# A change to a kernel

A Trainium2 kernel in Tile. Each change is traced through the code before it is run; then its result is given, and at the end why.

## The inputs

From the reference program:

~~~python
D_MODEL = 1024
BATCH = 1
SEQ = 1024
DEPTH = 2
DEC_BATCH = 1
DEC_SEQ = 64
PAST_LEN = 256
CHUNK = 64
HEAD_DIM = 64
A_HEADS = 4
A_BAND_CHUNKS = 8
A_REL_MAX = 128
A_REL_SIZE = (CHUNK - 1) + A_REL_MAX + 1
MLA_HEADS = 4
MLA_Q_RANK = 256
MLA_KV_RANK = 256
MLA_NOPE = 128
MLA_ROPE = 64
MLA_V = 128
SB_HEADS = 4
Q_BLOCK = 128
K_BLOCK = 128
Q_GROUPS = 8
BIG_POS = 2 ** 30
D_FF = 4 * D_MODEL
ROPE_THETA = 10000.0
EPS = 1e-6
NEG = -1e30
A_W = A_HEADS * HEAD_DIM
MLA_W = MLA_HEADS * MLA_V
SB_W = SB_HEADS * HEAD_DIM
MIX_W = A_W + MLA_W + SB_W
IN_COLS = 3 * A_W + MLA_Q_RANK + MLA_KV_RANK + MLA_ROPE + 3 * SB_W
kernel_name = "hybrid_chunkband_mla_stickbreak_stream_step"
_first_inputs = setup_inputs
_narrow_inputs = setup_inputs
~~~

The reference program's inputs, by name, type and shape:

~~~text
x_prompt: float32 [1, 1024, 1024]
x_sample: float32 [1, 64, 1024]
cache_a_k: float32 [2, 1, 256, 4, 64]
cache_a_v: float32 [2, 1, 256, 4, 64]
cache_mla_ckv: float32 [2, 1, 256, 256]
cache_mla_krope: float32 [2, 1, 256, 64]
cache_sb_k: float32 [2, 1, 256, 4, 64]
cache_sb_v: float32 [2, 1, 256, 4, 64]
g_mix: float32 [2, 1024]
w_in: float32 [2, 1024, 2112]
g_cq: float32 [2, 256]
g_ckv: float32 [2, 256]
w_uq: float32 [2, 256, 4, 192]
w_ukv: float32 [2, 256, 4, 256]
a_rel_bias: float32 [2, 4, 192]
g_out_a: float32 [2, 256]
g_out_mla: float32 [2, 512]
g_out_sb: float32 [2, 256]
w_out: float32 [2, 1024, 1024]
g_ffn: float32 [2, 1024]
w_up: float32 [2, 1024, 4096]
w_down: float32 [2, 4096, 1024]
g_final: float32 [1024]
~~~

## The kernel

This version passes the check below. Parts that the changes do not touch are left out, as marked.

~~~python
from contextlib import ExitStack
import numpy as np
import concourse.bass as bass
import concourse.tile as tile
from concourse import mybir
F32 = mybir.dt.float32
F32R = mybir.dt.float32r
BF16 = mybir.dt.bfloat16
AF = mybir.ActivationFunctionType
ALU = mybir.AluOpType
AX = mybir.AxisListType
PSUM = bass.MemoryType.PSUM
DRAM = bass.MemoryType.DRAM
DEPTH = 2
TP = 1024
TS = 64
T = TP + TS
# ... lines 18 to 20 left out
NKT = 11
CH = [(0, 384), (384, 384), (768, 320)]
KCH = [(0, 448), (448, 448), (896, 448)]
# ... lines 24 to 54 stand in the diff
class Kern:
    def __init__(self, tc, a):
        self.tc, self.nc, self.a = tc, tc.nc, a
    def pool(self, es, name, bufs=1, space=None, side="left"):
        kw = {} if space is None else dict(space=space)
        if space is not DRAM:
            kw["reuse_waits"] = "tile"
        if space is None:
            kw["side"] = side
        return es.enter_context(self.tc.tile_pool(name=name, bufs=bufs, **kw))
    def dma(self, out, in_):
        if in_.dtype == F32R:
            out, in_ = out.bitcast(F32), in_.bitcast(F32)
        return self.nc.sync.dma_start(out=out, in_=in_)
    def tt(self, out, a, b, op, eng=None):
# ... lines 70 to 104 stand in the diff
        ps = mm.tile([128, 512], F32, name="mm", tag="mm")[:, :n]
# ... lines 106 to 112 stand in the diff
            for k in range(8):
                hi, lo = at(H, 0, k, o, n), at(H, 1, k, o, n)
                g = self.gains[:, gcol + k:gcol + k + 1]
# ... lines 116 to 122 stand in the diff
            if rT is not None:
                ps = mm.tile([128, 512], F32, name="mm", tag="mm")[:, :6]
                nc.vector.memset(ps, 1.0)
                for i in range(3):
                    w = min(128, n - 128 * i)
                    for j in range(2):
                        nc.tensor.matmul(ps[:w, 2 * i:2 * i + 2], sh[:, j, 128 * i:128 * i + w], self.ones[:, 0:2],
                                         start=j == 0, stop=j == 1)
                self.rstd(rT[:, 6 * c:6 * c + 6], ps, 1024)
        return rs
    def norm_split(self, srcs, n, D, gcol, mm, hi, lo, done=None):
        nc = self.nc
        r = self.nt.tile([128, CW], F32, name="nr", tag="nr")[:, :n]
        self.rfeat(r, self.squares(srcs, n), D, mm)
        for k, x in enumerate(srcs):
            h = self.nt.tile([128, CW], F32, name="nh", tag="nsq", bufs=2)[:, :n]
            nc.vector.scalar_tensor_tensor(h, x, self.gains[:, gcol + k:gcol + k + 1], r, op0=ALU.mult, op1=ALU.mult)
            if hi:
                nc.scalar.copy(hi(k), h)
                self.lo(lo(k), h, hi(k))
            if done:
                done(k, h)
    def mm3(self, ps, whi, wlo, rhs, nk, n, first=True, last=True):
        nc = self.nc
        for k in range(nk):
            nc.tensor.matmul(ps, whi(k), rhs(0, k), start=first and k == 0, stop=False)
# ... lines 149 to 198 stand in the diff
        self.drain(l)
        self.queue.append((u, st))
    def drain(self, l):
        while self.queue:
            u, st = self.queue.pop(0)
            self.output(l, *u, *st)
    def values(self, l, grp):
# ... lines 206 to 211 stand in the diff
        nc, a = self.nc, self.a
        o, n = self.cols(i)
        ps = self.mm.tile([128, 512], F32, name="mm", tag="mm")
# ... lines 215 to 218 left out
        raw = self.vraw()
# ... lines 220 to 233 left out
        sp = self.stg.tile([128, 2 * CW], F32R, name="vsp", tag="split")[:, :512]
        sp = sp.rearrange("p (h l d) -> p h l d", h=4, l=2)
# ... lines 236 to 249 left out
    def krope(self, l):
        nc, a = self.nc, self.a
        hi, lo = self.weight(a["w_kr"][l], 8, 128)
        for (o, n), r in zip(CH, self.rmix):
            ps = self.proj(hi, lo, o, n)
            cs = self.stg.tile([128, CW], F32, name="cs", tag="raw")[:, :n]
            self.dma(cs, a["rope_k"][:, o:o + n])
            y = self.stg.tile([128, CW], F32, name="ky", tag="raw")[:, :n]
            self.tt(y, ps, r[:, :n], ALU.mult)
            self.tt(y, y, cs, ALU.mult, nc.gpsimd)
            nc.scalar.copy(cs[0:64], y[64:128])
            self.tt(y[0:64], y[0:64], cs[0:64], ALU.add)
            m = min(n, TP - o)
            self.dma(a["p_kr"][l, :, o:o + m], y[0:64, :m])
            if m < n:
                self.dma(a["s_kr"][l], y[0:64, m:n])
            sp = self.stg.tile([128, 2, CW], F32R, name="split", tag="split")[:, 0, :n]
            self.stack(sp, y)
# ... lines 268 to 273 stand in the diff
        self.stack(sp, raw)
        self.dma(self.scr["kr"][:, TP:TP + PAST], sp)
    def stack(self, sp, y):
        self.nc.scalar.copy(sp[0:64], y[0:64])
        self.lo(sp[64:128], y[0:64], sp[0:64])
    def Hx(self, j, k, o, n):
        return at(self.H, j, k, o, n)
    def proj(self, hi, lo, o, n):
        ps = self.mm.tile([128, 512], F32, name="mm", tag="mm")[:, :n]
        self.mm3(ps, lambda k: hi[:, k], lambda k: lo[:, k], lambda j, k: self.Hx(j, k, o, n), 8, n)
        return ps
    def ft_tile(self, l, name, t):
        nc, a = self.nc, self.a
        idx = {"qc": 0, "kc": 2, "cq": 4, "ckv": 6, "qa": 8, "ka": 10}[name] + t
        hi, lo = self.early.pop((l, name, t), None) or self.weight(a["w_ft"][l, idx], 8, 128)
        rows = slice(t * 128, t * 128 + 128)
        for (o, n), r in zip(CH, self.rmix):
            ps = self.proj(hi, lo, o, n)
            raw = self.stg.tile([128, CW], F32, name="raw", tag="raw")[:, :n]
            sp = self.stg.tile([128, 2, CW], F32R, name="split", tag="split")
            if name[0] == "q":
                sc = -0.125 if name == "qc" else 0.125
                nc.vector.scalar_tensor_tensor(raw, ps, sc, r[:, :n], op0=ALU.mult, op1=ALU.mult)
# ... lines 297 to 302 stand in the diff
            self.lo(sp[:, 1, :n], raw, sp[:, 0, :n], nc.gpsimd)
            dst = self.scr["k" + name[1]]
            m = min(n, TP - o)
# ... lines 306 to 312 left out
            if m < n:
                self.dma(dst[rows, :, TP + PAST:], sp[:, :, m:n])
                if name == "kc":
# ... lines 316 to 321 stand in the diff
            self.dma(raw, a["c_" + name][l, t])
            nc.scalar.copy(sp[:, 0], raw)
            self.lo(sp[:, 1], raw, sp[:, 0], nc.gpsimd)
            self.dma(self.scr["k" + name[1]][rows, :, TP:TP + PAST], sp)
            if name == "ka":
                self.dma(a["s_ak"][l, t, :, 0:192], raw[:, 64:PAST])
    def latent(self, l, name):
        nc, a = self.nc, self.a
        idx = {"cq": 4, "ckv": 6}[name]
        ws = [self.weight(a["w_ft"][l, idx + t], 8, 128) for t in range(2)]
        for (o, n), r in zip(CH, self.rmix):
            x = self.cp.tile([128, 2, CW], F32, name="lat", tag="P")
            for t in range(2):
                self.tt(x[:, t, :n], self.proj(*ws[t], o, n), r[:, :n], ALU.mult)
            m = min(n, TP - o)
            sp = [self.stg.tile([128, 2, CW], F32R, name="lsp", tag="split") for _ in range(2)]
            def done(k, h):
                dst = self.scr[name][:, k]
                if name == "cq":
                    self.dma(dst[:, :, o:o + n], sp[k][:, :, :n])
                    return
                self.dma(dst[:, :, o:o + m], sp[k][:, :, :m])
                self.dma(a["p_ckv"][l, k, :, o:o + m], h[:, :m])
                if m < n:
                    self.dma(dst[:, :, TP + PAST:], sp[k][:, :, m:n])
                    self.dma(a["s_ckv"][l, k], h[:, m:n])
# ... lines 348 to 353 stand in the diff
        self.qp = self.pool(es, "qp", 3, side="right")
        self.sp = self.pool(es, "sp", 2, side="right")
        self.cp = self.pool(es, "cp", 4, side="right")
# ... lines 357 to 365 stand in the diff
            return self.KV[kind, h]
        s = {"sb": "c", "a": "a"}[kind]
        K = self.kp.tile([128, KT], F32R, name="K", tag="K")
# ... lines 369 to 375 left out
    def load_q(self, name, h, t0, n, Q=None):
        if Q is None:
            Q = self.qp.tile([128, 2, 256], F32R, name="Q", tag="Q")
# ... lines 379 to 381 left out
    def scores(self, l, kind, h, g):
# ... lines 383 to 393 left out
        if kind == "mla":
            K, V = self.mla_kv[h]
            qq = self.sp.tile([128, 2, 2, 256], F32R, name="qq", tag="s")
            Q = self.load_q("qr", h, t0, tn, qq[:, 1])
            qn = qq[:, 0]
            self.dma(qn[:, :, :tn], self.scr["qn"][:, h, :, t0:t0 + tn])
        else:
            K, V = self.head_kv(kind, h)
            Q = self.load_q({"sb": "qc", "a": "qa"}[kind], h, t0, tn)
        P = []
# ... lines 404 to 412 stand in the diff
                sts += [(qn[:, 0, qo:qo + m], Kn[:, 0]), (qn[:, 0, qo:qo + m], Kn[:, 1]),
                        (qn[:, 1, qo:qo + m], Kn[:, 0])]
                K2 = Kr
            else:
                K2 = K
# ... lines 418 to 435 stand in the diff
        nc = self.nc
        items = {}
        for ti, (qo, m, blocks, i) in enumerate(tiles):
            for bi, (j, c, w) in enumerate(blocks):
# ... lines 440 to 449 left out
        packs.append(cur)
        O = self.mm.tile([128, 512], F32, name="O", tag="mm")
        total = sum(len(p) for p in packs)
        done = 0
# ... lines 454 to 460 stand in the diff
                    m = tiles[ti][1]
                    nc.tensor.transpose(tp[:w, cc:cc + m], P[ti][:, bi * 128:bi * 128 + w],
                                        self.cst[:m, C_ID:C_ID + m])
# ... lines 464 to 470 stand in the diff
                out = O[:, qo:qo + n]
                if kind == "mla":
# ... lines 473 to 493 left out
        acc = self.acc[kind == "mla"][r0:r1, t0:t0 + tn]
        if h == 0:
            nc.scalar.activation(acc, ob[r0:r1, :tn], AF.Square)
        else:
            sq = self.op.tile([128, 256], F32, name="osq", tag="oh")[r0:r1, :tn]
            nc.scalar.activation(sq, ob[r0:r1, :tn], AF.Square)
            self.tt(acc, acc, sq, ALU.add, nc.gpsimd)
# ... lines 501 to 525 stand in the diff
        return self.biases[l, h]
    def softmax(self, S, m, W, i, kind, l, h):
        nc = self.nc
        if kind == "a":
# ... lines 530 to 576 stand in the diff
        self.kr = self.p3.tile([128, KT], F32R, name="krs")
        self.dma(self.kr, self.scr["kr"])
        for o, n in ((0, 512), (512, 512), (TP + PAST, TS)):
            self.dma(ckv[:, :, :, o:o + n], self.scr["ckv"][:, :, :, o:o + n])
        raw = self.cp.tile([128, 2, 512], F32, name="cckv", tag="P")[:, :, :PAST]
        self.dma(raw, a["c_ckv"][l])
# ... lines 583 to 592 stand in the diff
            h = 2 * pr + hh
            kn = KN[:, hh]
            for o, n in KCH:
                ps = self.mm.tile([128, 512], F32, name="mm", tag="mm")[:, :n]
                self.mm3(ps, lambda k: uk[0][:, 2 * h + k], lambda k: uk[1][:, 2 * h + k],
# ... lines 598 to 603 stand in the diff
            n = 128 if j < 10 else 64
            o = 128 * j
            ps = self.mm.tile([128, 512], F32, name="mm", tag="mm")[:n, :256]
            for k in range(2):
                st = [ckv[:, k, s, o:o + n] for s in range(2)]
                nc.tensor.matmul(ps, st[0], uv[0][:, 2 * pr + k], start=k == 0, stop=False)
                nc.tensor.matmul(ps, st[0], uv[1][:, 2 * pr + k], start=False, stop=False)
# ... lines 611 to 616 stand in the diff
        self.mm = mm = self.pool(ex, "mm3", 8, PSUM)
        with ExitStack() as es:
            OH = self.hpool_tile("oh")
            opl = self.pool(es, "opl", 2, side="right")
            orp = self.pool(es, "orp", 2, side="right")
            for o, n in CH:
                self.dma(x[:, :, o:o + n], (self.scr["x"] if l else a["x"])[:, :, o:o + n])
                for gi, (k0, k1, accs) in enumerate(((6, 8, self.acc[0][0:64]), (0, 2, self.acc[0][64:128]),
                                                     (2, 6, self.acc[1]))):
                    p0, p1 = ((0, 64), (64, 128), (0, 128))[gi]
                    sh = self.nt.tile([128, 2, CW], F32R, name="nsh", tag="nsh")[p0:p1, :, :n]
# ... lines 628 to 631 left out
                    for k in range(k0, k1):
                        ob = opl.tile([128, CW], F32, name="ol", tag="ol", bufs=4)[:, :n]
                        self.dma(ob, self.scr["o"][:, k, o:o + n])
                        g = G_OUT + 8 * l + k
                        nc.vector.scalar_tensor_tensor(ob, ob, self.gains[:, g:g + 1], r, op0=ALU.mult, op1=ALU.mult)
                        nc.scalar.copy(at(OH, 0, k, o, n), ob)
                        self.lo(at(OH, 1, k, o, n), ob, at(OH, 0, k, o, n), nc.gpsimd)
            self.wx = self.pool(es, "wxo", 1, side="right")
            self.ft_pass(lambda d: a["w_out"][l, d], 8, x, lambda j, k, o, n: at(OH, j, k, o, n), mm)
    def phase3(self, l, last, ex):
# ... lines 642 to 671 stand in the diff
                    self.mm3(ps, lambda k: hi[:, k], lambda k: lo[:, k], lambda j, k: rhs(j, k, o, n), nk, n)
                    self.tt(x[:, d, o:o + n], ps, x[:, d, o:o + n], ALU.add)
# ... lines 674 to 681 left out
    def ffn_block(self, l, b, x, H, rs, up, tp, mm):
        nc, a = self.nc, self.a
        U = []
        for f in range(4):
            hi, lo = self.weight(a["w_up"][l, 4 * b + f], 8, 128)
            pss = [mm.tile([128, 512], F32, name="mm", tag="mm") for _ in CH]
# ... lines 688 to 693 left out
            for ps, r, (o, n) in zip(pss, rs, CH):
                t = tp.tile([128, CW], F32, name="t", tag="t")[:, :n]
                u2 = tp.tile([128, CW], F32, name="u2", tag="u2")[:, :n]
                nc.vector.scalar_tensor_tensor(t, ps[:, :n], 0.0, r[:, :n], op0=ALU.max, op1=ALU.mult)
                nc.scalar.activation(u[:, 0, o:o + n], t, AF.Square)
                self.tt(u2, t, t, ALU.mult, nc.gpsimd)
                self.lo(u[:, 1, o:o + n], u2, u[:, 0, o:o + n])
# ... lines 701 to 707 stand in the diff
            if len(d2s) == 1:
                for d, hi, lo in tiles:
                    pss = [mm.tile([128, 512], F32, name="mm", tag="mm") for _ in CH]
                    self.mm3w(pss, lambda k: hi[:, k], lambda k: lo[:, k], rhs, 4)
# ... lines 712 to 716 left out
                        ps = mm.tile([128, 512], F32, name="mm", tag="mm")[:, :n]
                        self.mm3(ps, lambda k: hi[:, k], lambda k: lo[:, k], lambda j, k: rhs(j, k, o, n), 4, n)
                        self.tt(x[:, d, o:o + n], ps, x[:, d, o:o + n], ALU.add)
    def build(self):
        nc, a, tc = self.nc, self.a, self.tc
        with ExitStack() as es:
            cp = self.pool(es, "const", 1)
# ... lines 724 to 731 stand in the diff
            self.cst = cp.tile([128, C_END], F32, name="cst")
            self.dma(self.cst, a["consts"])
            self.gains = cp.tile([128, G_END], F32, name="gains")
# ... lines 735 to 747 stand in the diff
            self.scr = {}
            for n, s, d in (("x", [128, 8, T], F32), ("o", [128, 8, T], F32),
                            ("qc", [256, 2, T], F32R), ("qa", [256, 2, T], F32R), ("qr", [256, 2, T], F32R),
                            ("kc", [256, 2, KT], F32R), ("ka", [256, 2, KT], F32R), ("kr", [128, KT], F32R),
                            ("qn", [128, 4, 2, T], F32R),
                            ("vsb", [128, 4, NKT, 128], F32R), ("va", [128, 4, NKT, 128], F32R),
                            ("cq", [128, 2, 2, T], F32R), ("ckv", [128, 2, 2, KT], F32R)):
                self.scr[n] = dp.tile(s, d, name="scr_" + n)
# ... lines 756 to 765 stand in the diff
                    self.acc = [accp.tile([128, T], F32, name=f"acc{i}") for i in range(2)]
                    self.phase1(l)
                    ex = ExitStack()
# ... lines 769 to 772 left out
    K, M = w.shape
# ... lines 774 to 777 left out
def layout(inp):
# ... lines 779 to 784 left out
    qa, ka, va, cq, ckv, kr, qc, kc, vc = (c(0, 256), c(256, 256), c(512, 256), c(768, 256), c(1024, 256),
                                           c(1280, 64), c(1344, 256), c(1600, 256), c(1856, 256))
    ft = np.concatenate([qc, kc, cq, ckv, qa, ka], 2)
    d["w_ft"] = np.stack([_tiles(ft[l], 8, 128) for l in range(DEPTH)])
# ... lines 789 to 793 left out
    side = lambda w, m: np.concatenate(list(_tiles(w, 2, m)), 1)
# ... lines 795 to 813 left out
    d["gains"] = np.concatenate(g, 1)
    t, s = np.arange(128)[:, None], np.arange(256)[None, :]
# ... lines 816 to 822 stand in the diff
    "p_kr": (DEPTH, 64, TP), "p_sbk": (DEPTH, 2, 128, TP), "p_sbv": (DEPTH, TP, 256),
    "s_ak": (DEPTH, 2, 128, PAST), "s_av": (DEPTH, PAST, 256), "s_ckv": (DEPTH, 2, 128, TS),
    "s_kr": (DEPTH, 64, TS), "s_sbk": (DEPTH, 2, 128, TS), "s_sbv": (DEPTH, TS, 256),
}
def unlayout(r):
    y = r["y"].transpose(1, 0, 2).reshape(1024, T).T
    ft = lambda z: np.swapaxes(z.reshape(DEPTH, 256, -1), 1, 2)
# ... lines 830 to 836 left out
def kernel(**inputs):
    import concourse.bacc as _bacc
    from concourse.bass_utils import run_bass_kernel_spmd as _run
    nc = _bacc.Bacc("TRN2", target_bir_lowering=False, num_devices=1)
    arrays = layout(inputs)
# ... lines 842 to 848 stand in the diff
~~~

## The check

Each version is built for the chip and then run in the instruction-level simulator with its race detector on. The run must end, and the outputs must be finite and agree with the reference within bounds. A version can fail by a data race, a semaphore race, a deadlock, NaN or inf, wrong values, a read of memory that it has not written, or a refusal by the build. The simulator fills memory that was never written with NaN and refuses most reads of bytes that still belong to an earlier tile. Tile gives a tile its slot at its first write; tiles of one tag take their slots in the order in which the code first writes them, while other ready work may be reordered; a deadlock over slots is found when the kernel is built.

## Change 1, to the kernel above

~~~diff
--- before.py
+++ after.py
@@ -24,31 +24,32 @@
 CW = 384
 WSLOT = 1024
 EPS = 1e-6
+N_SB = 15
 NEG = -1e30
 LN2 = 0.6931471805599453
 MLA_SCALE = 192 ** -0.5
 G_MIX, G_FFN, G_OUT, G_FIN, G_CQ, G_CKV, G_END = 0, 16, 32, 48, 56, 60, 64
-C_ID, C_U1, C_U2, C_NEG, C_SBB, C_SBM, C_END = 0, 128, 256, 384, 448, 576, 704
+C_ID, C_SBB, C_END = 0, 128, 256
+B_U1, B_U2, B_NEG, B_END = 0, 128, 256, 320
 def rope_tables():
     inv = (10000.0 ** (-np.arange(32) / 32)).astype(np.float32)
     pos = np.concatenate([np.arange(TP), PAST + np.arange(TS)]).astype(np.float32)
     ang = (pos[:, None] * inv[None]).astype(np.float32).astype(np.float64)
     return np.cos(ang).astype(np.float32), np.sin(ang).astype(np.float32)
 def constants():
-    c = np.zeros((128, C_END), np.float32)
+    c, b = np.zeros((128, C_END), np.float32), np.zeros((128, B_END), np.float32)
     i = np.arange(128)
     c[:, C_ID:C_ID + 128] = np.eye(128)
-    c[0, C_U1:C_U1 + 64] = 1
-    c[0, C_U2 + 64:C_U2 + 128] = 1
-    c[0, C_NEG:C_NEG + 64] = NEG
+    b[0, B_U1:B_U1 + 64] = 1
+    b[0, B_U2 + 64:B_U2 + 128] = 1
+    b[0, B_NEG:B_NEG + 64] = NEG
     causal = i[None, :] < i[:, None]
-    c[:, C_SBB:C_SBB + 128] = np.where(causal, NEG, 40.0)
-    c[:, C_SBM:C_SBM + 128] = np.where(causal, 1.0, 0.0)
+    c[:, C_SBB:C_SBB + 128] = np.where(causal, NEG, 200.0)
     cos, sin = rope_tables()
     cf = np.concatenate([cos.T] * 4, 0)
     sf = np.concatenate([-sin.T, sin.T] * 2, 0)
     kf = np.concatenate([cf[:64], sf[:64]], 0)
-    return c, np.ascontiguousarray(np.stack([cf, sf], 1)), kf
+    return c, b, np.ascontiguousarray(np.stack([cf, sf], 1)), kf
 def at(H, j, k, o, n):
     c = min(o // CW, 2)
     return H[c][:, j, k, o - c * CW:o - c * CW + n]
@@ -70,35 +71,43 @@
         (eng or self.nc.vector).tensor_tensor(out, a, b, op=op)
     def lo(self, out, x, hi, eng=None):
         self.tt(out, x, hi.bitcast(F32), ALU.subtract, eng)
-    def weight(self, src, kt, m, lo_eng=None, pool=None):
-        raw = self.wraw.tile([128, WSLOT], F32, name="wraw", tag="wraw")[:, :kt * m]
+    def weight(self, src, kt, m, pool=None):
+        w = (pool or self.wp).tile([128, 2, WSLOT], F32R, name="w", tag="w")[:, :, :kt * m]
+        w = w.rearrange("p j (k m) -> p j k m", k=kt)
+        raw = self.wr.tile([128, WSLOT], F32, name="wraw", tag="wraw")[:, :kt * m]
         raw = raw.rearrange("p (k m) -> p k m", k=kt)
         self.dma(raw, src)
-        w = (pool or self.wp).tile([128, 2, WSLOT], F32R, name="w", tag="w")[:, :, :kt * m]
-        w = w.rearrange("p j (k m) -> p j k m", k=kt)
         self.nc.scalar.copy(w[:, 0], raw)
-        self.lo(w[:, 1], raw, w[:, 0], lo_eng)
+        self.lo(w[:, 1], raw, w[:, 0], self.weng)
         return w[:, 0], w[:, 1]
     def rstd(self, out, ss, D, p=128):
         nc = self.nc
-        m = self.nt.tile([128, CW], F32, name="nm", tag="nm")[:p, :ss.shape[-1]]
+        m = self.nt.tile([128, CW], F32, name="nm", tag="nsq", bufs=2)[:p, :ss.shape[-1]]
         nc.scalar.activation(out, ss, AF.Ln, scale=2.0 ** -40 / D, bias=self.cb[:p, 0:1])
         nc.scalar.activation(out, out, AF.Exp, scale=-0.5, bias=self.cb[:p, 1:2])
         nc.scalar.activation(m, ss, AF.Identity, scale=-0.5 / D, bias=self.cb[:p, 2:3])
         self.tt(m, m, out, ALU.mult)
         self.tt(m, m, out, ALU.mult)
         nc.vector.scalar_tensor_tensor(out, m, 1.5, out, op0=ALU.add, op1=ALU.mult)
-    def squares(self, srcs, n, add_eng=None):
-        nc = self.nc
-        acc = self.nt.tile([128, CW], F32, name="nacc", tag="nacc")[:, :n]
+    def squares(self, srcs, n, np=None):
+        nc = self.nc
+        pool, bufs = (np, 3) if np else (self.nt, 2)
+        new = lambda tag, bufs: pool.tile([128, CW], F32, name=tag, tag=tag, bufs=bufs)[:, :n]
+        accs, engs = {}, {}
         for k, x in enumerate(srcs):
-            sq = self.nt.tile([128, CW], F32, name="nsq", tag="nsq", bufs=2)[:, :n] if k else acc
-            nc.scalar.activation(sq, x, AF.Square)
-            if k:
-                self.tt(acc, acc, sq, ALU.add, add_eng)
-        sh = self.nt.tile([128, 2, CW], F32R, name="nsh", tag="nsh")[:, :, :n]
-        nc.vector.tensor_copy(sh[:, 0], acc)
-        self.lo(sh[:, 1], acc, sh[:, 0])
+            e = int(np is not None and k % 3 == 2)
+            if e not in accs:
+                accs[e] = new(f"nacc{e}", 2 if np else 1)
+                nc.scalar.activation(accs[e], x, AF.Square)
+            else:
+                sq = new("nsq", bufs)
+                nc.scalar.activation(sq, x, AF.Square)
+                self.tt(accs[e], accs[e], sq, ALU.add, nc.gpsimd if e else None)
+        if 1 in accs:
+            self.tt(accs[0], accs[0], accs[1], ALU.add)
+        sh = pool.tile([128, 2, CW], F32R, name="nsh", tag="nsh", bufs=2 if np else 1)[:, :, :n]
+        nc.vector.tensor_copy(sh[:, 0], accs[0])
+        self.lo(sh[:, 1], accs[0], sh[:, 0])
         return sh
     def rfeat(self, out, sh, D, mm, ones=None):
         n = sh.shape[-1]
@@ -106,7 +115,7 @@
         for j in range(2):
             self.nc.tensor.matmul(ps, self.ones if ones is None else ones, sh[:, j], start=j == 0, stop=j == 1)
         self.rstd(out, ps, D)
-    def prep(self, x, gcol, H, mm, rT=None):
+    def prep(self, x, gcol, H, mm, np, rT=None):
         nc = self.nc
         rs = []
         for c, (o, n) in enumerate(CH):
@@ -116,7 +125,7 @@
                 nc.scalar.activation(hi, x[:, k, o:o + n], AF.Copy, scale=g)
                 nc.vector.scalar_tensor_tensor(lo, x[:, k, o:o + n], g, hi.bitcast(F32),
                                                op0=ALU.mult, op1=ALU.subtract)
-            sh = self.squares([x[:, k, o:o + n] for k in range(8)], n, nc.gpsimd)
+            sh = self.squares([x[:, k, o:o + n] for k in range(8)], n, np)
             r = self.rp.tile([128, CW], F32, name="r", tag="r")
             self.rfeat(r[:, :n], sh, 1024, mm)
             rs.append(r)
@@ -149,50 +158,49 @@
             nc.tensor.matmul(ps, whi(k), rhs(1, k), start=False, stop=False)
             nc.tensor.matmul(ps, wlo(k), rhs(0, k), start=False, stop=last and k == nk - 1)
     def phase1(self, l):
-        a = self.a
+        nc, a = self.nc, self.a
         with ExitStack() as e0:
             self.open_attn(e0)
             self.queue = []
-            self.p2 = self.pool(e0, "p2", 1, side="right")
+            self.weng = nc.gpsimd
             with ExitStack() as e1:
                 self.stg = self.pool(e1, "stg", 2, side="right")
-                self.ft_tile(l, "kc", 0)
-                self.values(l, "sb")
+                for g in (self.ft_tile(l, "kc", 0), self.values(l, "sb"), self.ft_tile(l, "qc", 0)):
+                    list(g)
                 self.cached_values(l)
-                self.ft_tile(l, "qc", 0)
-                fill = [(1, lambda: self.ft_tile(l, "kc", 1)), (1, lambda: self.ft_tile(l, "qc", 1)),
-                        (2, lambda: self.latent(l, "cq")), (2, lambda: self.latent(l, "ckv")),
-                        (1, lambda: self.krope(l)),
-                        (1, lambda: self.ft_tile(l, "ka", 0)), (1, lambda: self.ft_tile(l, "qa", 0)),
-                        (2, lambda: self.values(l, "a")),
-                        (1, lambda: self.ft_tile(l, "ka", 1)), (1, lambda: self.ft_tile(l, "qa", 1))]
+                ft = lambda name, t: (3, self.ft_tile(l, name, t))
+                one = [ft("kc", 1), ft("qc", 1), (3, self.krope(l)), ft("ka", 0), ft("qa", 0), (6, self.values(l, "a")),
+                       ft("ka", 1), ft("qa", 1)]
+                two = [(6, self.latent(l, "cq")), (6, self.latent(l, "ckv"))]
+                two += [(1, self.mla_queries(l, g)) for g in range(5)]
                 units = [("sb", h, g) for h in range(4) for g in (4, 0, 1, 2, 3)]
-                self.mix(l, units[:16], fill)
+                self.mix(l, units[:N_SB], one, two)
             self.p3 = self.pool(e0, "p3", 1, side="right")
-            self.mix(l, units[16:], [(2, lambda: self.mla_queries(l)), (2, lambda: self.mla_load(l)),
-                                     (2, lambda: self.mla_pair(l, 0))])
-            for pr in range(2):
-                if pr:
-                    self.mla_pair(l, 1)
-                units = []
-                for g in (4, 0, 1, 2, 3):
-                    for h in (2 * pr, 2 * pr + 1):
-                        units += [("mla", h, g)] + ([("a", h, g)] if pr == 0 else [])
-                    if pr == 0:
-                        units += []
-                if pr == 0:
-                    units += [("a", h, g) for h in (2, 3) for g in (4, 0, 1, 2, 3)]
-                self.mix(l, units, [])
+            band = [("a", h, g) for h in range(4) for g in (4, 0, 1, 2, 3)]
+            self.mix(l, units[N_SB:] + band[:5], [(1, self.mla_load(l)), (4, self.mla_pair(l, 0))])
+            mla = [("mla", h, g) for g in (4, 0, 1, 2, 3) for h in (0, 1)]
+            self.mix(l, [u for p in zip(mla, band[5:15]) for u in p])
+            self.mix(l, band[15:], [(4, self.mla_pair(l, 1))])
+            self.mix(l, [("mla", h, g) for g in (0, 1, 2, 4, 3) for h in (2, 3)])
             self.drain(l)
-    def mix(self, l, units, fill):
-        tot, done, c = sum(w for w, _ in fill), 0, 0
-        for w, f in fill:
-            f()
-            c += w
-            while done < len(units) * c / tot:
-                self.push(l, units[done])
-                done += 1
-        for u in units[done:]:
+        self.weng = nc.vector
+    def mix(self, l, units, *streams):
+        tot = [sum(w for w, _ in st) for st in streams]
+        gens = [(c for _, g in st for c in g) for st in streams]
+        done = [0.0] * len(streams)
+        pushed = 0
+        live = set(range(len(streams)))
+        while live:
+            i = min(live, key=lambda i: done[i] / tot[i])
+            c = next(gens[i], None)
+            if c is None:
+                live.remove(i)
+                continue
+            done[i] += c
+            while pushed < len(units) * min(1, sum(done) / sum(tot)):
+                self.push(l, units[pushed])
+                pushed += 1
+        for u in units[pushed:]:
             self.push(l, u)
     def push(self, l, u):
         st = self.scores(l, *u)
@@ -206,6 +214,7 @@
         ws = [self.weight(self.a["w_v" + grp][l, :, 4 * i:4 * i + 4], 4, 256) for i in range(2)]
         for i in range(NT):
             self.value_tile(l, grp, i, lambda j, k: ws[k // 4][j][:, k % 4])
+            yield 0.67
     def cols(self, t):
         return (t * 128, 128) if t < 8 else (TP, TS)
     def value_tile(self, l, grp, i, w):
@@ -268,6 +277,7 @@
             self.dma(self.scr["kr"][:, o:o + m], sp[:, :m])
             if m < n:
                 self.dma(self.scr["kr"][:, TP + PAST:], sp[:, m:n])
+            yield 1
         raw = self.stg.tile([128, CW], F32, name="raw", tag="raw")[:, :PAST]
         sp = self.stg.tile([128, 2, CW], F32R, name="split", tag="split")[:, 0, :PAST]
         self.dma(raw[0:64], a["c_kr"][l])
@@ -297,6 +307,7 @@
                 nc.scalar.copy(sp[:, 0, :n], raw)
                 self.lo(sp[:, 1, :n], raw, sp[:, 0, :n], nc.gpsimd)
                 self.dma(self.scr["q" + name[1]][rows, :, o:o + n], sp[:, :, :n])
+                yield 1
                 continue
             self.tt(raw, ps, r[:, :n], ALU.mult)
             nc.scalar.copy(sp[:, 0, :n], raw)
@@ -316,6 +327,7 @@
                     self.dma(a["s_sbk"][l, t], raw[:, m:n])
                 else:
                     self.dma(a["s_ak"][l, t, :, 192:256], raw[:, m:n])
+            yield 1
         if name[0] == "k":
             raw = self.stg.tile([128, CW], F32, name="raw", tag="raw")[:, :PAST]
             sp = self.stg.tile([128, 2, CW], F32R, name="split", tag="split")[:, :, :PAST]
@@ -348,6 +360,7 @@
             gcol = (G_CQ if name == "cq" else G_CKV) + 2 * l
             self.norm_split([x[:, k, :n] for k in range(2)], n, 256, gcol, self.mm,
                             lambda k: sp[k][:, 0, :n], lambda k: sp[k][:, 1, :n], done)
+            yield 2
     def open_attn(self, es):
         self.kp = self.pool(es, "kp", 2, side="right")
         self.vp = self.pool(es, "vp", 2, side="right")
@@ -357,9 +370,8 @@
         self.pt = self.pool(es, "pt", 4, side="right")
         self.sm = self.pool(es, "sm", 4, side="right")
         self.op = self.pool(es, "op", 1, side="right")
-        self.ps_s = self.pool(es, "ps_s", 2, PSUM)
-        self.ps_t = self.pool(es, "ps_t", 2, PSUM)
-        self.mm = self.pool(es, "mm", 2, PSUM)
+        self.ps_s = self.pool(es, "ps_s", 5, PSUM)
+        self.mm = self.pool(es, "mm", 3, PSUM)
         self.KV = {}
     def head_kv(self, kind, h):
         if (kind, h) in self.KV:
@@ -404,9 +416,9 @@
         for qo, m, blocks, i in tiles:
             W = sum(b[2] for b in blocks)
             c0 = blocks[0][1]
-            S = self.ps_s.tile([128, 1024], F32, name="S", tag="S")
-            off = 0 if W <= 512 else 512 - W // 2
-            pieces = [(off, c0, W)] if W <= 512 else [(off, c0, W // 2), (512, c0 + W // 2, W // 2)]
+            np = 1 if W <= 512 else 2
+            pw = W // np
+            S = [self.ps_s.tile([128, 512], F32, name="S", tag="S") for _ in range(np)]
             sts = []
             if kind == "mla":
                 Kn, Kr = K
@@ -418,18 +430,18 @@
             sts += [(Q[:, j, qo:qo + m], K2) for j in range(2)]
             masks = []
             if kind != "sb" and i < 8:
-                masks.append((C_U1, off + W - 64))
+                masks.append((B_U1, S[-1][:, pw - 64:pw]))
                 if kind == "a" and i >= 4:
-                    masks.append((C_U2, off))
+                    masks.append((B_U2, S[0][:, 0:64]))
             for si, (st, mv) in enumerate(sts):
                 last = si == len(sts) - 1
                 if last:
                     for u, mo in masks:
-                        nc.tensor.matmul(S[:, mo:mo + 64], self.cbf[:, u - C_U1:u - C_U1 + 128],
-                                         self.cbf[:, C_NEG - C_U1:C_NEG - C_U1 + 64], start=False, stop=False)
-                for po, kc, pw in pieces:
-                    nc.tensor.matmul(S[:m, po:po + pw], st, mv[:, kc:kc + pw], start=si == 0, stop=last)
-            S = S[:m, off:off + W]
+                        nc.tensor.matmul(mo, self.cbf[:, u:u + 128],
+                                         self.cbf[:, B_NEG:B_NEG + 64], start=False, stop=False)
+                for p in range(np):
+                    nc.tensor.matmul(S[p][:m, :pw], st, mv[:, c0 + p * pw:c0 + p * pw + pw], start=si == 0, stop=last)
+            S = [s[:m, :pw] for s in S]
             P.append(self.stick(S, m, W, i) if kind == "sb" else self.softmax(S, m, W, i, kind, l, h))
         return tiles, P, V, t0, tn
     def output(self, l, kind, h, g, tiles, P, V, t0, tn):
@@ -454,7 +466,7 @@
         for pack in packs:
             kw = pack[0][0][1]
             width = sum(x[2] for x in pack)
-            tp = self.ps_t.tile([128, 512], F32, name="Tp", tag="Tp")
+            tp = self.ps_s.tile([128, 512], F32, name="Tp", tag="S")
             for (j, w), c, n in pack:
                 cc = c
                 for ti, bi in items[j, w]:
@@ -464,7 +476,8 @@
                     cc += m
             pt = self.pt.tile([128, 2, 512], F32R, name="PT", tag="PT")
             nc.scalar.copy(pt[:kw, 0, :width], tp[:kw, :width])
-            self.lo(pt[:kw, 1, :width], tp[:kw, :width], pt[:kw, 0, :width])
+            nc.vector.scalar_tensor_tensor(pt[:kw, 1, :width], tp[:kw, :width], 1.0, pt[:kw, 0, :width].bitcast(F32),
+                                           op0=ALU.min, op1=ALU.subtract)
             for (j, w), c, n in pack:
                 qo = tiles[items[j, w][0][0]][0]
                 first, last = done == 0, done == total - 1
@@ -501,25 +514,29 @@
     def stick(self, S, m, W, i):
         nc = self.nc
         dw = 128 if i < 8 else 64
-        d0 = W - dw
-        self.tt(S[:, d0:W], S[:, d0:W], self.cst[:m, C_SBB:C_SBB + dw], ALU.max)
+        pw = W // len(S)
+        Sd = S[-1][:, pw - dw:pw]
+        self.tt(Sd, Sd, self.cst[:m, C_SBB:C_SBB + dw], ALU.max)
         e = self.cp.tile([128, 1024], F32, name="e", tag="P")[:m, :W]
         s = self.sp.tile([128, 1024], F32, name="s", tag="s")[:m, :W]
         G = e
-        nc.scalar.activation(e, S, AF.Abs)
+        for p, Sp in enumerate(S):
+            nc.scalar.activation(e[:, p * pw:p * pw + pw], Sp, AF.Abs)
         nc.scalar.activation(e, e, AF.Exp, scale=-1.0)
         nc.scalar.activation(e, e, AF.Ln, bias=1.0)
-        nc.vector.scalar_tensor_tensor(s, S, 0.0, e, op0=ALU.max, op1=ALU.add)
-        nc.gpsimd.tensor_scalar(G[:, W - 1:W], s[:, W - 1:W], -1.0, 0.0, op0=ALU.mult, op1=ALU.add)
-        nc.vector.tensor_tensor_scan(G[:, 0:W - 1][:, ::-1], S[:, 1:W][:, ::-1], s[:, 0:W - 1][:, ::-1],
-                                     G[:, W - 1:W], op0=ALU.add, op1=ALU.subtract)
+        for p, Sp in enumerate(S):
+            c = slice(p * pw, p * pw + pw)
+            nc.vector.scalar_tensor_tensor(s[:, c], Sp, 0.0, e[:, c], op0=ALU.max, op1=ALU.add)
+        nc.vector.tensor_scalar(G[:, W - 1:W], s[:, W - 1:W], -1.0, None, op0=ALU.mult)
+        for p in reversed(range(len(S))):
+            c0, c1, z = max(p * pw - 1, 0), p * pw + pw - 1, int(p == 0)
+            nc.vector.tensor_tensor_scan(G[:, c0:c1][:, ::-1], S[p][:, z:pw][:, ::-1], s[:, c0:c1][:, ::-1],
+                                         G[:, c1:c1 + 1], op0=ALU.add, op1=ALU.subtract)
         nc.scalar.activation(G, G, AF.Exp)
-        nc.gpsimd.tensor_scalar(G, G, 1.0, 1.0, op0=ALU.min, op1=ALU.mult)
-        self.tt(G[:, d0:W], G[:, d0:W], self.cst[:m, C_SBM:C_SBM + dw], ALU.mult, nc.gpsimd)
         return G
     def band_bias(self, l, h):
         if self.biases.get((l, h)) is None:
-            b = self.p2.tile([128, 256], F32, name="bias", tag="bias", bufs=2)
+            b = self.p3.tile([128, 256], F32, name="bias", tag="bias", bufs=2)
             self.dma(b, self.a["rel"][l, :, h])
             self.nc.vector.tensor_scalar(b, b, self.relc[:, 4 * l + h:4 * l + h + 1], None, op0=ALU.subtract)
             self.biases[l, h] = b
@@ -530,47 +547,57 @@
             dw = 128 if i < 8 else 64
             b = min(W, 128 + dw)
             bias = self.band_bias(l, h)
-            self.tt(S[:, W - b:W], S[:, W - b:W], bias[:m, 128 + dw - b:128 + dw], ALU.add)
-        mx = self.sm.tile([128, 4], F32, name="mx", tag="mx")
-        nc.vector.tensor_reduce(mx[:m, 1:2], S, op=ALU.max, axis=AX.X, negate=True)
+            Sb = S[-1][:, W // len(S) - b:]
+            self.tt(Sb, Sb, bias[:m, 128 + dw - b:128 + dw], ALU.add)
+        mx = self.sm.tile([128, 6], F32, name="mx", tag="mx")[:m]
         P = self.cp.tile([128, 1024], F32, name="P", tag="P")[:m, :W]
-        nc.scalar.activation(P, S, AF.Exp, bias=mx[:m, 1:2], accum_out=mx[:m, 2:3])
-        nc.vector.reciprocal(mx[:m, 3:4], mx[:m, 2:3])
-        nc.gpsimd.tensor_scalar(P, P, mx[:m, 3:4], 0.0, op0=ALU.mult, op1=ALU.add)
+        pw = W // len(S)
+        for p, Sp in enumerate(S):
+            nc.vector.tensor_reduce(mx[:, p:p + 1], Sp, op=ALU.max, axis=AX.X, negate=True)
+        if len(S) == 2:
+            self.tt(mx[:, 0:1], mx[:, 0:1], mx[:, 1:2], ALU.min)
+        for p, Sp in enumerate(S):
+            nc.scalar.activation(P[:, p * pw:p * pw + pw], Sp, AF.Exp, bias=mx[:, 0:1], accum_out=mx[:, 2 + p:3 + p])
+        if len(S) == 2:
+            self.tt(mx[:, 2:3], mx[:, 2:3], mx[:, 3:4], ALU.add)
+        nc.vector.reciprocal(mx[:, 4:5], mx[:, 2:3])
+        nc.gpsimd.tensor_scalar(P, P, mx[:, 4:5], 0.0, op0=ALU.mult, op1=ALU.add)
         return P
-    def mla_queries(self, l):
+    def mla_queries(self, l, g):
         nc, a = self.nc, self.a
-        wr = self.weight(a["w_uqr"][l], 4, 128)
-        wn = self.weight(a["w_uqn"][l], 8, 128)
-        for o in range(0, T, 256):
-            n = min(256, T - o)
-            cq = self.cp.tile([128, 2, 2, 256], F32R, name="cqc", tag="P")[:, :, :, :n]
-            self.dma(cq, self.scr["cq"][:, :, :, o:o + n])
-            cs = self.sp.tile([128, 2, 512], F32, name="cs", tag="s")[:, :, :n]
-            self.dma(cs, a["rope_q"][:, :, o:o + n])
-            def proj(w, i):
-                ps = self.mm.tile([128, 512], F32, name="mm", tag="mm")[:, :n]
-                self.mm3(ps, lambda k: w[0][:, 2 * i + k], lambda k: w[1][:, 2 * i + k], lambda j, k: cq[:, k, j], 2, n)
-                return ps
-            for pr in range(2):
-                ps = proj(wr, pr)
-                y = self.cp.tile([128, 2, 512], F32, name="y", tag="P")[:, :, :n]
-                nc.scalar.activation(y[:, 0], ps, AF.Copy, scale=MLA_SCALE)
-                for b in range(4):
-                    self.dma(y[32 * b:32 * b + 32, 1], y[32 * (b ^ 1):32 * (b ^ 1) + 32, 0])
-                self.tt(y, y, cs, ALU.mult, nc.gpsimd)
-                self.tt(y[:, 0], y[:, 0], y[:, 1], ALU.add, nc.gpsimd)
-                sp = self.qp.tile([128, 2, 256], F32R, name="rsp", tag="Q")[:, :, :n]
-                nc.scalar.copy(sp[:, 0], y[:, 0])
-                self.lo(sp[:, 1], y[:, 0], sp[:, 0])
-                self.dma(self.scr["qr"][128 * pr:128 * pr + 128, :, o:o + n], sp)
-            for h in range(4):
-                ps = proj(wn, h)
-                sp = self.qp.tile([128, 2, 256], F32R, name="nsp", tag="Q")[:, :, :n]
-                nc.scalar.activation(sp[:, 0], ps, AF.Copy, scale=MLA_SCALE)
-                nc.vector.scalar_tensor_tensor(sp[:, 1], ps, MLA_SCALE, sp[:, 0].bitcast(F32),
+        if g == 0:
+            self.wq = self.weight(a["w_uqr"][l], 4, 128), self.weight(a["w_uqn"][l], 8, 128)
+        o, n = (256 * g, 256) if g < 4 else (TP, TS)
+        cq = self.cp.tile([128, 2, 2, 256], F32R, name="cqc", tag="P")[:, :, :, :n]
+        self.dma(cq, self.scr["cq"][:, :, :, o:o + n])
+        cy = self.cp.tile([128, 4, 256], F32, name="cy", tag="P")[:, :, :n]
+        cs, y = cy[:, 0:2], cy[:, 2:4]
+        self.dma(cs, a["rope_q"][:, :, o:o + n])
+        def proj(w, i):
+            ps = self.mm.tile([128, 512], F32, name="mm", tag="mm")[:, :n]
+            self.mm3(ps, lambda k: w[0][:, 2 * i + k], lambda k: w[1][:, 2 * i + k], lambda j, k: cq[:, k, j], 2, n)
+            return ps
+        sp = self.sp.tile([128, 2, 2, 256], F32R, name="qsp", tag="s")[:, :, :, :n]
+        for pr in range(2):
+            ps = proj(self.wq[0], pr)
+            nc.vector.scalar_tensor_tensor(y[:, 0], ps, MLA_SCALE, cs[:, 0], op0=ALU.mult, op1=ALU.mult)
+            for b in range(4):
+                p, q = 32 * b, 32 * (b ^ 1)
+                nc.scalar.activation(y[p:p + 32, 1], ps[q:q + 32], AF.Copy, scale=MLA_SCALE)
+            self.tt(y[:, 1], y[:, 1], cs[:, 1], ALU.mult, nc.gpsimd)
+            self.tt(y[:, 0], y[:, 0], y[:, 1], ALU.add, nc.gpsimd)
+            nc.scalar.copy(sp[:, pr, 0], y[:, 0])
+            self.lo(sp[:, pr, 1], y[:, 0], sp[:, pr, 0])
+            self.dma(self.scr["qr"][128 * pr:128 * pr + 128, :, o:o + n], sp[:, pr])
+        for h2 in range(2):
+            sp = self.sp.tile([128, 2, 2, 256], F32R, name="qsp", tag="s")[:, :, :, :n]
+            for e in range(2):
+                ps = proj(self.wq[1], 2 * h2 + e)
+                nc.scalar.activation(sp[:, e, 0], ps, AF.Copy, scale=MLA_SCALE)
+                nc.vector.scalar_tensor_tensor(sp[:, e, 1], ps, MLA_SCALE, sp[:, e, 0].bitcast(F32),
                                                op0=ALU.mult, op1=ALU.subtract)
-                self.dma(self.scr["qn"][:, h, :, o:o + n], sp)
+            self.dma(self.scr["qn"][:, 2 * h2:2 * h2 + 2, :, o:o + n], sp)
+        yield 1
     def mla_load(self, l):
         nc, a = self.nc, self.a
         self.ckv = ckv = self.lp.tile([128, 2, 2, KT], F32R, name="ckvn", tag="H")
@@ -583,10 +610,10 @@
         nc.scalar.copy(ckv[:, :, 0, TP:TP + PAST], raw)
         self.lo(ckv[:, :, 1, TP:TP + PAST], raw, ckv[:, :, 0, TP:TP + PAST])
         self.mla_kv = {}
-        self.uk = self.weight(a["w_uk"][l], 8, 128)
-        self.uv = self.weight(a["w_uv"][l], 4, 256)
+        yield 1
     def mla_pair(self, l, pr):
-        nc, ckv, uk, uv = self.nc, self.ckv, self.uk, self.uv
+        nc, ckv = self.nc, self.ckv
+        uk, uv = self.weight(self.a["w_uk"][l], 8, 128), self.weight(self.a["w_uv"][l], 4, 256)
         KN = self.lp.tile([128, 2, 2, KT], F32R, name="kn", tag="H")
         V = self.lp.tile([128, 2, NKT, 256], F32R, name="vm", tag="H")
         for hh in range(2):
@@ -598,6 +625,7 @@
                          lambda j, k: ckv[:, k, j, o:o + n], 2, n)
                 nc.scalar.copy(kn[:, 0, o:o + n], ps)
                 self.lo(kn[:, 1, o:o + n], ps, kn[:, 0, o:o + n])
+                yield 0.33
             c = 128 * hh
             self.mla_kv[h] = (kn, self.kr), (lambda s, j, w, V=V, c=c: V[:w, s, j, c:c + 128])
         for j in range(NKT):
@@ -611,6 +639,7 @@
                 nc.tensor.matmul(ps, st[1], uv[0][:, 2 * pr + k], start=False, stop=k == 1)
             nc.scalar.copy(V[:n, 0, j], ps)
             self.lo(V[:n, 1, j], ps, V[:n, 0, j])
+            yield 0.18
     def merge(self, l, ex):
         nc, a = self.nc, self.a
         self.x = x = self.pool(ex, "xp", 1).tile([128, 8, T], F32, name="x")
@@ -642,30 +671,45 @@
         nc, a, x, mm = self.nc, self.a, self.x, self.mm
         with ExitStack() as es:
             H2 = self.hpool_tile("h2")
-            rs = self.prep(x, G_FFN + 8 * l, H2, mm)
+            with ExitStack() as e2:
+                rs = self.prep(x, G_FFN + 8 * l, H2, mm, self.pool(e2, "np", 1, side="right"))
             with ExitStack() as e2:
                 up = self.pool(e2, "up", 4, side="right")
                 self.wx = self.pool(e2, "wx", 1, side="right")
                 tp = self.pool(e2, "tp", 1, side="right")
                 for b in range(8):
                     self.ffn_block(l, b, x, H2, rs, up, tp, mm)
+            np = self.pool(es, "np", 1, side="right")
             if last:
                 for o, n in CH:
-                    self.norm_split([x[:, k, o:o + n] for k in range(8)], n, 1024, G_FIN, mm, None, None,
-                                    lambda k, h: self.dma(a["y"][:, k, o:o + n], h))
+                    self.final(x, o, n, mm, np)
             else:
                 for o, n in CH:
                     self.dma(self.scr["x"][:, :, o:o + n], x[:, :, o:o + n])
-                self.norm_mix(l + 1, x, mm)
+                self.norm_mix(l + 1, x, mm, np)
+    def final(self, x, o, n, mm, np):
+        nc = self.nc
+        r = self.rp.tile([128, CW], F32, name="r", tag="r")[:, :n]
+        self.rfeat(r, self.squares([x[:, k, o:o + n] for k in range(8)], n, np), 1024, mm)
+        y = np.tile([128, 8, CW], F32, name="y", tag="y", bufs=2)[:, :, :n]
+        for k in range(8):
+            g = self.gains[:, G_FIN + k:G_FIN + k + 1]
+            if k % 3 == 2:
+                nc.scalar.activation(y[:, k], x[:, k, o:o + n], AF.Copy, scale=g)
+                self.tt(y[:, k], y[:, k], r, ALU.mult, nc.gpsimd)
+            else:
+                nc.vector.scalar_tensor_tensor(y[:, k], x[:, k, o:o + n], g, r, op0=ALU.mult, op1=ALU.mult)
+            if k % 2:
+                self.dma(self.a["y"][:, k - 1:k + 1, o:o + n], y[:, k - 1:k + 1])
     def hpool_tile(self, name):
         return [self.lp.tile([128, 2, 8, CW], F32R, name=name, tag="H") for _ in CH]
-    def norm_mix(self, l, x, mm):
+    def norm_mix(self, l, x, mm, np):
         self.H = self.hpool_tile("h")
         self.rT = self.rp.tile([128, 18], F32, name="rT", tag="rT", bufs=2)
-        self.rmix = self.prep(x, G_MIX + 8 * l, self.H, mm, self.rT)
+        self.rmix = self.prep(x, G_MIX + 8 * l, self.H, mm, np, self.rT)
     def ft_pass(self, src, nk, x, rhs, mm):
         for ds in ([0, 1, 2], [3], [4], [5, 6, 7]):
-            ws = [self.weight(src(d), 8, 128, None, self.wx if len(ds) > 1 and d == ds[1] else None) for d in ds]
+            ws = [self.weight(src(d), 8, 128, self.wx if len(ds) > 1 and d == ds[1] else None) for d in ds]
             for o, n in CH:
                 for d, (hi, lo) in zip(ds, ws):
                     ps = mm.tile([128, 512], F32, name="mm", tag="mm")[:, :n]
@@ -701,7 +745,7 @@
             U.append(u)
         rhs = lambda j, k, o, n: U[k][:, j, o:o + n]
         for d2s in ([0], [1], [2], [3]) if b < 7 else ([0], [1, 2, 3]):
-            ws = [self.weight(a["w_dn"][l, b, d2], 8, 128, None, self.wx if b == 7 and d2 == 2 else None)
+            ws = [self.weight(a["w_dn"][l, b, d2], 8, 128, self.wx if b == 7 and d2 == 2 else None)
                   for d2 in d2s]
             tiles = [(2 * d2 + e, w[0][:, 4 * e:4 * e + 4], w[1][:, 4 * e:4 * e + 4])
                      for d2, w in zip(d2s, ws) for e in range(2)]
@@ -724,8 +768,9 @@
             dp = self.pool(es, "scratch", 1, DRAM)
             self.nt = self.pool(es, "nt", 1)
             self.rp = self.pool(es, "rp", 3)
-            self.wraw = self.pool(es, "wraw", 2)
-            self.wp = self.pool(es, "wp", 2)
+            self.wp = self.pool(es, "wp", 3)
+            self.wr = self.pool(es, "wr", 2)
+            self.weng = nc.vector
             self.early, self.biases = {}, {}
             self.lp = self.pool(es, "H", 3)
             nc.scalar.preload_act_table_set("natural_log_exp_and_others")
@@ -735,13 +780,15 @@
             self.dma(self.gains, a["gains"])
             self.relc = cp.tile([128, 8], F32, name="relc")
             self.dma(self.relc, a["relc"])
-            self.cbf = cp.tile([128, C_SBB - C_U1], BF16, name="cbf")
-            nc.vector.tensor_copy(self.cbf, self.cst[:, C_U1:C_SBB])
+            self.cbf = cp.tile([128, B_END], BF16, name="cbf")
+            units = self.nt.tile([128, CW], F32, name="units", tag="nsq", bufs=2)[:, :B_END]
+            self.dma(units, a["units"])
+            nc.vector.tensor_copy(self.cbf, units)
             self.cb = cp.tile([128, 4], F32, name="cb")
             nc.vector.memset(self.cb[:, 0:1], EPS * 2.0 ** -40)
             nc.vector.memset(self.cb[:, 1:2], -20.0 * LN2)
             nc.vector.memset(self.cb[:, 2:3], -0.5 * EPS)
-            one = cp.tile([128, 128], F32, name="one")
+            one = self.nt.tile([128, CW], F32, name="one", tag="nsq", bufs=2)[:, :128]
             nc.vector.memset(one, 1.0)
             self.ones = cp.tile([128, 128], F32R, name="ones")
             nc.vector.tensor_copy(self.ones, one)
@@ -756,10 +803,11 @@
             self.early[0, "kc", 0] = self.weight(a["w_ft"][0, 2], 8, 128)
             with ExitStack() as e0:
                 x = self.pool(e0, "x0", 1, side="right").tile([128, 8, T], F32, name="x")
+                np = self.pool(e0, "np", 1, side="right")
                 mm = self.pool(e0, "mm0", 4, PSUM)
                 for o, n in CH:
                     self.dma(x[:, :, o:o + n], a["x"][:, :, o:o + n])
-                self.norm_mix(0, x, mm)
+                self.norm_mix(0, x, mm, np)
             for l in range(DEPTH):
                 with ExitStack() as ea:
                     accp = self.pool(ea, "accp", 1, side="right")
@@ -816,7 +864,7 @@
     idx = np.clip(128 + t - s, -63, 128) + 63
     d["rel"] = f["a_rel_bias"][:, :, idx].transpose(0, 2, 1, 3)
     d["relc"] = np.broadcast_to(f["a_rel_bias"][:, :, 191].reshape(1, 8), (128, 8))
-    d["consts"], d["rope_q"], d["rope_k"] = constants()
+    d["consts"], d["units"], d["rope_q"], d["rope_k"] = constants()
     return {k: np.ascontiguousarray(v) for k, v in d.items()}
 OUTS = {
     "y": (128, 8, T), "p_ak": (DEPTH, 2, 128, 512), "p_av": (DEPTH, 512, 256), "p_ckv": (DEPTH, 2, 128, TP),
@@ -842,7 +890,7 @@
     aps = {n: nc.dram_tensor("in_" + n, v.shape, mybir.dt.from_np(v.dtype), kind="ExternalInput").ap()
            for n, v in arrays.items()}
     aps.update({n: nc.dram_tensor("out_" + n, s, F32, kind="ExternalOutput").ap() for n, s in OUTS.items()})
-    with tile.TileContext(nc) as tc:
+    with tile.TileContext(nc, schedule_with_timeline_sim=True) as tc:
         Kern(tc, aps).build()
     r = _run(nc, [{"in_" + n: v for n, v in arrays.items()}], core_ids=[0])
     return unlayout({n: r.results[0]["out_" + n] for n in OUTS})
~~~

### Trace

1. Hunks in order.
   - Constants: `cst` shrinks to 256 columns, the bf16 units move to a `units` input, the stick mask becomes 200, and `N_SB = 15` is new.
   - `weight`: takes `w` (pool `wp`, now 3 slots) and `raw` (`wr`, 2), low half on `self.weng`.
   - `rstd`/`squares`/`prep`: share `nsq` and take an optional pool `np`.
   - `phase1`/`mix`: the fill functions become generators, drawn from two weighted streams.
   - `values`, `krope`, `ft_tile`, `latent`: gain yields.
   - `open_attn`: PSUM becomes `ps_s` 5 and `mm` 3.
   - `scores`/`output`/`stick`/`softmax`: S becomes a list of one-bank tiles; `Tp` uses tag `S`.
   - `mla_queries(l, g)`: keeps `self.wq` over five calls; `mla_load` and `mla_pair` yield.
   - `phase3`/`final`/`build`/`kernel`: `np` pool, new `y` tile, timeline scheduling.

2. Stick mask: does 200 leave weight on masked keys? There S = 200, `e` = exp(-200) underflows to 0, s = 200, and the scan gives -200 + 200 - 200 = -200, so exp gives 0. The first unmasked key sees -200 + 200 - s, which is exact. The removed mask multiply is covered. The removed clamp reappears in `output`: `min(tp, 1) - hi`, so hi + lo still sums to min(tp, 1). It has one PSUM input and one SBUF input. Closed.

3. S pieces: for W = 640, two banks of 320 columns; W = 1024 gives two of 512. The diagonal 128 columns and the bias's 256 columns lie inside the last piece, since W > 512 gives pw ≥ 320 at these widths. Each piece has its own bank, so `start` in one cannot clear another's written bits, the zero region being one 2 KiB bank by the Trainium skill's PSUM page. In the scan, for W = 640, p = 1 writes G[319:639] from S[1][0:320] with seed G[639]; p = 0 writes G[0:319] from S[0][1:320] with seed G[319], already written. Closed.

4. PSUM banks: 5 + 3 = 8. Closed.

5. SBUF in attention, per partition. Left: const 2480, `nt` 9216, `rp` 4800, `wp` 24576, `wr` 8192, H 73728: 122992. Right: acc 8704, kp 10752, vp about 11264, qp 6144, sp 8192, cp 16384, pt 16384, sm 128, stg 9216: 87168. The sum is 210160 against about 212,800, leaving about 2,650 for `op`. Its tags are partly in lines left out; `oh` is 1024, and one more tile of that size gives 212208. No refusal follows from the printed lines, though the margin is small. `p3` (5376 + 2048) follows `stg` and is smaller.

6. New names: `units` is loaded before `tensor_copy(self.cbf, units)`, and `one` is memset in an `nsq` slot before `ones` is copied. `self.nt` is opened before both. In `mla_queries` the partition-swapped `nc.scalar.activation(y[p:p + 32, 1], ps[q:q + 32], ...)` starts at multiples of 32 and is a single-input move. Closed.

7. The generators make weights live across yields. How many `w` tiles are live at once against the three slots? `latent` holds two for three chunks, `values` holds two for all its tiles, `ft_tile` and `krope` one, and `self.wq` two until g = 4.

8. `mix` by hand for `one` and `two`. Totals: one = 3·5 + 6 + 3·2 = 27; two = 6 + 6 + 5 = 17. The stream with the smaller done/tot goes next. (one, two): (1,0), (1,2), (4,2), (4,4), (7,4), (7,6), (10,6), (10,8), (13,8), (13,10). At (10,8) the live weights are `ka0` 1 and `ckv` 2: three, which fits. At (13,10) they are `qa0` 1 and `ckv` 2, which fits. Then 14, 15 finish `qa0`, at 15/27 = 0.556 against 10/17 = 0.588.

9. The next draw enters `values(l, "a")`, which calls `weight` twice with `ckv`'s third chunk not yet emitted. Is that already a cycle? The first value weight takes `qa0`'s slot; the second waits for `ckv`. Two value tiles are emitted (15.67, 16.34 = 0.605) before `ckv` chunk 3. Pushes: 15·25/44 = 8.52 and 15·26.34/44 = 8.98 both stop at 9 units, so no unit comes between. The two value tiles may take `mm` slots with the `ws[0]` matmuls and wait for `ws[1]`; the third `mm` slot serves `ckv`'s `proj` for t = 0 and 1. Those projections drain into `x` of tag `P`, so the `ckv` weights can be released. The body of `vraw()` is left out, so whether it adds an obstacle is not settled; on printed lines this place can unwind.

10. Next trips: two = 12 (0.70588). One continues 17.01, 17.68, 18.35, 19.02 (0.70444, still smaller), 19.69 (0.729). At 0.67 each, seven value tiles are now emitted, i = 0..6. `cols` covers t < 8 and then the 64-row tile, so there are nine; `NT` itself is left out, but 9·0.67 = 6.03 fits the weight 6. Tiles 7 and 8 remain, and they read `ws[k // 4]` for both weights.

11. Stream two is drawn now: `mla_queries(l, 0)` runs `self.wq = self.weight(a["w_uqr"]...), self.weight(a["w_uqn"]...)`. Slots: value weight 0, value weight 1, and `w_uqr` in the third, freed by `ckv`. `w_uqn` needs a fourth. `w_uqr` is read by later calls up to g = 4, so only a value weight can give way, and its last reader is value tile 8, not yet emitted.

12. Can tiles 7 and 8 be reordered ahead of the blocked work? `mla_queries` emits `proj(self.wq[1], 2 * h2 + e)` four times, each with a fresh tile of tag `mm`. Its very first matmul, `whi(0)`, reads `w_uqn`, so that `mm` tile cannot be first written until `w_uqn` exists. Value tile 7 opens `ps = mm.tile(... tag="mm")` later in code, as 13/17 = 0.765 > 0.729. Tiles of one tag are first written in code order, so value tile 7's first matmul must follow the h = 0 projection's. This differs from step 9, where the blocked tiles could take their slots.

13. The cycle: the value weights wait for tile 8's matmuls; tiles 7 and 8 wait for the `mm` order behind the `w_uqn` projections; those wait for `w_uqn`; `w_uqn` waits for a value weight's slot. A push between only adds more `mm` tiles behind. No reordering of other ready work breaks it.

14. Remaining places: `final`'s `y` takes 24576 bytes beside 16896 for `squares`, after `up`, `wx` and `tp` close; 122992 + 34816 + 41472 = 199280 fits. `mla_pair(l, 0)` holds two weights with no competing stream, and `mla_load` takes none.

15. Ranking: the slot cycle between `w_uqn` and the value weights follows on every schedule that keeps tag order, and is met while the build allocates slots, before any simulation. The SBUF margin of step 5 is the only earlier risk and is not shown to fail. The forecast is a deadlock over the `w` slots in layer 0's first `mix`.

Verdict before the run: it deadlocks (chance of passing: 6 in 100).

### Result

The version deadlocked.

~~~text
DeadlockException: Deadlock detected!
Tile K_4243 (needed by I-4245, InstDMACopy from kernel.py::69) is waiting for a slot of tag 'K' (without tag= or offset=, a tile's tag is its name) of pool 'kp' (bufs=2); all of that tag's slots are held by K_2720, K_3846.
Tile ckvn_3836 (needed by I-3839, InstDMACopy from kernel.py::69) is waiting for a slot of tag 'H' of pool 'H' (bufs=3); all of that tag's slots are held by h_125, h_126, h_127.
Tile wraw_3571 (needed by I-3572, InstDMACopy from kernel.py::69) is waiting for a slot of tag 'wraw' (without tag= or offset=, a tile's tag is its name) of pool 'wr' (bufs=2); all of that tag's slots are held by wraw_2900, wraw_3182.
Tile w_2899 (needed by I-2902, InstTensorCopy from kernel.py::80) is waiting for a slot of tag 'w' (without tag= or offset=, a tile's tag is its name) of pool 'wp' (bufs=3); all of that tag's slots are held by w_2411, w_2416, w_2894.
Tile Q_3924 (needed by I-3925, InstDMACopy from kernel.py::69) is waiting for a slot of tag 'Q' (without tag= or offset=, a tile's tag is its name) of pool 'qp' (bufs=3); all of that tag's slots are held by Q_3411, Q_3637, Q_3852.
Tile cy_3104 (needed by I-3105, InstDMACopy from kernel.py::69) is waiting for a slot of tag 'P' of pool 'cp' (bufs=4); all of that tag's slots are held by cqc_2904, cqc_3102, e_2990, e_3003.
If the tiles on a line above must be live at the same time, raise bufs= for their tag or give some of them another tag.
  line 893, in kernel: with tile.TileContext(nc, schedule_with_timeline_sim=True) as tc:
~~~

## Trying a fix

Steps 11 to 13 found this. w_2899 is the `w_uqn` weight, w_2894 the `w_uqr` one, and w_2411 with w_2416 are the two value weights. The repair puts every generator that holds two weights in one stream, `values(l, "a")` included.

~~~diff
--- before.py
+++ after.py
@@ -170,7 +170,7 @@
                 self.cached_values(l)
                 ft = lambda name, t: (3, self.ft_tile(l, name, t))
-                one = [ft("kc", 1), ft("qc", 1), (3, self.krope(l)), ft("ka", 0), ft("qa", 0), (6, self.values(l, "a")),
+                one = [ft("kc", 1), ft("qc", 1), (3, self.krope(l)), ft("ka", 0), ft("qa", 0),
                        ft("ka", 1), ft("qa", 1)]
-                two = [(6, self.latent(l, "cq")), (6, self.latent(l, "ckv"))]
+                two = [(6, self.latent(l, "cq")), (6, self.latent(l, "ckv")), (6, self.values(l, "a"))]
                 two += [(1, self.mla_queries(l, g)) for g in range(5)]
                 units = [("sb", h, g) for h in range(4) for g in (4, 0, 1, 2, 3)]
~~~

Stream one now holds at most one `w` tile and stream two at most two, so three slots serve every interleaving. Totals become 21 and 23; `kc` 1 and `qc` 1 still finish before unit 10 reads them. No space is added. What remains is a fault the deadlock hid: the narrow SBUF margin of step 5, a race, or a value error in the rewritten scores and softmax. Chance of passing: 80 in 100.

The patched version passed the check.

The run confirms that three `w` slots serve the patched order; it proves nothing for a chip, where the patched version was not run. The patch cures the fault for the check. It no longer draws `values(l, "a")` in turn with the latents and `mla_queries`; those are still drawn in turn with stream one. The repair's "every generator that holds two weights" is true of this `mix` only: `mla_pair` also holds two, in later ones.

## Why change 1 failed

The deciding rule is stated by the check: tiles of one tag are first written in code order, so a blocked `mm` tile holds back those behind it, whatever else is reordered. A slot returns only after its tile's last use, which for these weights is its last reader. Before the change each fill ran to its end before the next began, so the value pair and the query pair never overlapped and two slots sufficed.

On a chip. The build stops while the instructions are being ordered, so no program exists and nothing reaches a chip.

The trace in hindsight. Step 1 is loose: only `squares` takes `np` as an option, `prep` requires it and `rstd` has no such argument. Step 5 counts `cb` at 16 bytes where padding makes it 32, so its sums and that of step 14 are 16 bytes low, which changes no conclusion. Steps 10 to 13 decided the forecast. The message confirms that `w` slots ran out; the `mm` order of step 12 is not named in it and remains likely. Step 5 rested on left-out widths for `vp` and the tags of `op`; the patched version adds no space and was not refused, which bears the step out. Steps 9 and 10 rested on the left-out `vraw` and `NT`. cqc_3102 shows that the traced code went on to query group 1, as the count gives after the ninth value tile: 21.03/27 = 0.779 against 13/17 = 0.765. The patched version leaves the stick lines of step 2 as they were and its outputs agreed with the reference within bounds, as that step expects.

To carry over. When run-to-completion fills become generators drawn in turn, count the tiles of each tag that stay live across yields in all streams at the actual draw order, and compare that with `bufs`. If they exceed it, check whether the last reader of a held tile stands behind the waiting tile's readers, through data or through the order of another shared tag.
